# Row schedule of the gathered top-16 choices around the dense gate round

A Trainium2 kernel in raw Bass, reviewed for correctness before it was run.

## The reference

~~~python
import math
import jax, jax.numpy as jnp
from jax import lax
import numpy as np
D_MODEL = 1024
BATCH = 1
SEQ = 512
DEPTH = 1
MIX_WIDTH = D_MODEL
SGU_WIDTH = MIX_WIDTH // 2
SGU_HEADS = 4
SGU_HEAD_DIM = SGU_WIDTH // SGU_HEADS
SGU_CHUNK = 128
RET_WIDTH = MIX_WIDTH - SGU_WIDTH
RET_HEADS = 4
RET_HEAD_DIM = RET_WIDTH // RET_HEADS
RET_CHUNK = 128
ROPE_BASE = 10000.0
IN_WIDTH = 2 * SGU_WIDTH + 4 * RET_WIDTH
IN_SPLITS = (SGU_WIDTH, 2 * SGU_WIDTH, 2 * SGU_WIDTH + RET_WIDTH,
             2 * SGU_WIDTH + 2 * RET_WIDTH, 2 * SGU_WIDTH + 3 * RET_WIDTH)
PEER_HEADS = 8
PEER_N_KEYS = 128
PEER_N_EXPERTS = PEER_N_KEYS * PEER_N_KEYS
PEER_TOPK = 16
PEER_QUERY_DIM = 256
PEER_KEY_DIM = PEER_QUERY_DIM // 2
PEER_TOKEN_BLOCK = 128
LN_EPS = 1e-5
GN_EPS = 1e-5
DEEPNORM_ALPHA = (2.0 * DEPTH) ** 0.25
DEEPNORM_BETA = (8.0 * DEPTH) ** -0.25
kernel_name = "hybrid_sgu_retention_peer_deepnorm"
def _layer_norm(x, w, b):
    xf = x.astype(jnp.float32)
    mu = xf.mean(-1, keepdims=True)
    var = jnp.square(xf - mu).mean(-1, keepdims=True)
    return ((xf - mu) * lax.rsqrt(var + LN_EPS) * w + b).astype(x.dtype)
def _rotary(x):
    s, dh = x.shape[1], x.shape[-1]
    half = dh // 2
    inv = ROPE_BASE ** (-jnp.arange(half, dtype=jnp.float32) / half)
    ang = jnp.arange(s, dtype=jnp.float32)[:, None] * inv[None, :]
    cos = jnp.cos(ang)[:, None, :]
    sin = jnp.sin(ang)[:, None, :]
    x1, x2 = x[..., :half], x[..., half:]
    return jnp.concatenate([x1 * cos - x2 * sin, x1 * sin + x2 * cos], -1).astype(x.dtype)
def _spatial_gating_group(u, v, ln_w, ln_b, w_s, b_s):
    u = jax.nn.gelu(u, approximate=False)
    v = _layer_norm(jax.nn.gelu(v, approximate=False), ln_w, ln_b)
    b, s, w = v.shape
    c = s // SGU_CHUNK
    vr = v.reshape(b, c, SGU_CHUNK, SGU_HEADS, SGU_HEAD_DIM)
    mixed = jnp.einsum('hlm,bcmhd->bclhd', w_s, vr) + b_s.T[None, None, :, :, None]
    return u * mixed.reshape(b, s, w).astype(u.dtype)
def _retention_one_direction(q, k, v, log_g, include_diag):
    b, h, s, dk = q.shape
    dv = v.shape[-1]
    L = RET_CHUNK
    c = s // L
    q = q.reshape(b, h, c, L, dk)
    k = k.reshape(b, h, c, L, dk)
    v = v.reshape(b, h, c, L, dv)
    pos = jnp.arange(L, dtype=jnp.float32)
    diff = pos[:, None] - pos[None, :]
    mask = (diff >= 0) if include_diag else (diff > 0)
    decay = jnp.where(mask[None], jnp.exp(jnp.maximum(diff, 0.0)[None] * log_g[:, None, None]), 0.0)
    scores = jnp.einsum('bhcld,bhcmd->bhclm', q, k) * decay[None, :, None]
    o_inner = jnp.einsum('bhclm,bhcmv->bhclv', scores, v)
    k_w = jnp.exp((L - 1 - pos)[None, :] * log_g[:, None])
    chunk_state = jnp.einsum('bhcld,bhclv->bhcdv', k * k_w[None, :, None, :, None], v)
    g_chunk = jnp.exp(L * log_g)[:, None, None]
    def step(state, s_c):
        return g_chunk * state + s_c, state
    _, prev = lax.scan(step, jnp.zeros_like(chunk_state[:, :, 0]), jnp.moveaxis(chunk_state, 2, 0))
    prev = jnp.moveaxis(prev, 0, 2)
    q_w = jnp.exp((pos + 1.0)[None, :] * log_g[:, None])
    o_cross = jnp.einsum('bhcld,bhcdv->bhclv', q * q_w[None, :, None, :, None], prev)
    return (o_inner + o_cross).reshape(b, h, s, dv)
def _retention_group(q, k, v, g, decay_fwd, decay_bwd, gn_w):
    b, s, _ = q.shape
    out_dtype = q.dtype
    q = _rotary(q.reshape(b, s, RET_HEADS, RET_HEAD_DIM))
    k = _rotary(k.reshape(b, s, RET_HEADS, RET_HEAD_DIM)) * (RET_HEAD_DIM ** -0.5)
    v = v.reshape(b, s, RET_HEADS, RET_HEAD_DIM)
    q, k, v = (t.transpose(0, 2, 1, 3) for t in (q, k, v))
    lg_f = jax.nn.log_sigmoid(decay_fwd.astype(jnp.float32))
    lg_b = jax.nn.log_sigmoid(decay_bwd.astype(jnp.float32))
    o_f = _retention_one_direction(q, k, v, lg_f, True)
    flip = lambda t: jnp.flip(t, axis=2)
    o_b = flip(_retention_one_direction(flip(q), flip(k), flip(v), lg_b, False))
    o = (o_f + o_b).transpose(0, 2, 1, 3).astype(jnp.float32)
    mu = o.mean(-1, keepdims=True)
    var = jnp.square(o - mu).mean(-1, keepdims=True)
    on = ((o - mu) * lax.rsqrt(var + GN_EPS)).reshape(b, s, RET_WIDTH) * gn_w
    return (jax.nn.silu(g.astype(jnp.float32)) * on).astype(out_dtype)
def _peer(h, w_q, sub_keys, u_tab, v_tab):
    b, s, d = h.shape
    q = (h @ w_q).reshape(b, s, PEER_HEADS, 2, PEER_KEY_DIM)
    scores = jnp.einsum('bshpd,hpnd->bshpn', q, sub_keys)
    top_s, top_i = lax.top_k(scores, PEER_TOPK)
    cand_s = top_s[..., 0, :, None] + top_s[..., 1, None, :]
    cand_i = top_i[..., 0, :, None] * PEER_N_KEYS + top_i[..., 1, None, :]
    cand_s = cand_s.reshape(b, s, PEER_HEADS, PEER_TOPK * PEER_TOPK)
    cand_i = cand_i.reshape(b, s, PEER_HEADS, PEER_TOPK * PEER_TOPK)
    best_s, best_pos = lax.top_k(cand_s, PEER_TOPK)
    expert_idx = jnp.take_along_axis(cand_i, best_pos, axis=-1)
    gates = jax.nn.softmax(best_s.astype(jnp.float32), axis=-1)
    n_blocks = (b * s) // PEER_TOKEN_BLOCK
    n_sel = PEER_HEADS * PEER_TOPK
    xb = h.reshape(n_blocks, PEER_TOKEN_BLOCK, d)
    ib = expert_idx.reshape(n_blocks, PEER_TOKEN_BLOCK, n_sel)
    gb = gates.reshape(n_blocks, PEER_TOKEN_BLOCK, n_sel).astype(h.dtype)
    def block(args):
        xt, it, gt = args
        act = jax.nn.gelu(jnp.einsum('td,ted->te', xt, u_tab[it]), approximate=False)
        return jnp.einsum('te,ted->td', gt * act, v_tab[it])
    out = lax.map(block, (xb, ib, gb))
    return out.reshape(b, s, d)
def setup_inputs(seed: int = 0) -> dict:
    key = jax.random.key(seed)
    ks = jax.random.split(key, 20)
    f32 = jnp.float32
    nrm = lambda k, shape, scale: jax.random.normal(k, shape, f32) * scale
    base_decay = jnp.asarray(np.log(2.0 ** (5.0 + np.arange(RET_HEADS)) - 1.0), f32)
    return {
        "x": jax.random.normal(ks[0], (BATCH, SEQ, D_MODEL), f32),
        "w_in": nrm(ks[1], (DEPTH, D_MODEL, IN_WIDTH), D_MODEL ** -0.5),
        "sgu_ln_w": 1.0 + nrm(ks[2], (DEPTH, SGU_WIDTH), 0.02),
        "sgu_ln_b": nrm(ks[3], (DEPTH, SGU_WIDTH), 0.02),
        "sgu_w_s": nrm(ks[4], (DEPTH, SGU_HEADS, SGU_CHUNK, SGU_CHUNK), SGU_CHUNK ** -0.5),
        "sgu_b": 1.0 + nrm(ks[5], (DEPTH, SGU_HEADS, SGU_CHUNK), 0.02),
        "ret_decay_fwd": base_decay[None] + nrm(ks[6], (DEPTH, RET_HEADS), 0.05),
        "ret_decay_bwd": base_decay[None] + nrm(ks[7], (DEPTH, RET_HEADS), 0.05),
        "ret_gn_w": 1.0 + nrm(ks[8], (DEPTH, RET_WIDTH), 0.02),
        "w_out": nrm(ks[9], (DEPTH, MIX_WIDTH, D_MODEL), DEEPNORM_BETA * MIX_WIDTH ** -0.5),
        "ln1_w": 1.0 + nrm(ks[10], (DEPTH, D_MODEL), 0.02),
        "ln1_b": nrm(ks[11], (DEPTH, D_MODEL), 0.02),
        "peer_w_q": nrm(ks[12], (DEPTH, D_MODEL, PEER_HEADS * PEER_QUERY_DIM), D_MODEL ** -0.5),
        "peer_sub_keys": nrm(ks[13], (DEPTH, PEER_HEADS, 2, PEER_N_KEYS, PEER_KEY_DIM), PEER_KEY_DIM ** -0.5),
        "peer_u": nrm(ks[14], (DEPTH, PEER_N_EXPERTS, D_MODEL), D_MODEL ** -0.5),
        "peer_v": nrm(ks[15], (DEPTH, PEER_N_EXPERTS, D_MODEL), DEEPNORM_BETA),
        "ln2_w": 1.0 + nrm(ks[16], (DEPTH, D_MODEL), 0.02),
        "ln2_b": nrm(ks[17], (DEPTH, D_MODEL), 0.02),
    }
def reference(x, w_in, sgu_ln_w, sgu_ln_b, sgu_w_s, sgu_b, ret_decay_fwd, ret_decay_bwd, ret_gn_w,
              w_out, ln1_w, ln1_b, peer_w_q, peer_sub_keys, peer_u, peer_v, ln2_w, ln2_b):
    for l in range(DEPTH):
        proj = x @ w_in[l]
        a_u, a_v, r_q, r_k, r_v, r_g = jnp.split(proj, IN_SPLITS, axis=-1)
        a_out = _spatial_gating_group(a_u, a_v, sgu_ln_w[l], sgu_ln_b[l], sgu_w_s[l], sgu_b[l])
        r_out = _retention_group(r_q, r_k, r_v, r_g, ret_decay_fwd[l], ret_decay_bwd[l], ret_gn_w[l])
        mixed = jnp.concatenate([a_out, r_out], axis=-1) @ w_out[l]
        h = _layer_norm(DEEPNORM_ALPHA * x + mixed, ln1_w[l], ln1_b[l])
        ffn = _peer(h, peer_w_q[l], peer_sub_keys[l], peer_u[l], peer_v[l])
        x = _layer_norm(DEEPNORM_ALPHA * h + ffn, ln2_w[l], ln2_b[l])
    return x
_drawn_inputs = setup_inputs
def setup_inputs(seed=0):
    import zlib
    import numpy as np
    out = dict(_drawn_inputs(seed))
    spreads = {}
    factors = {'sgu_ln_w': 3.209,
     'sgu_ln_b': 3.275,
     'sgu_b': 3.139,
     'ret_gn_w': 3.358,
     'ln2_w': 2.855,
     'ln2_b': 2.874}
    for name, (base, spread) in spreads.items():
        noise = np.random.default_rng([zlib.crc32(name.encode()), seed]).standard_normal(out[name].shape)
        drawn = base * np.exp(spread * noise) if base else spread * noise
        out[name] = __import__('jax').numpy.asarray(drawn.astype(out[name].dtype))
    for name, factor in factors.items():
        out[name] = (out[name] * factor).astype(out[name].dtype)
    return out
~~~

## The kernel before

This version produced NaN or inf:

~~~text
NonfiniteError: pieces has 1024 nonfinite elements, 3.125%
~~~

Parts that the change does not touch are left out, as marked.

~~~python
import numpy as np
import concourse.bass as bass
from concourse import mybir
from contextlib import ExitStack
P = 128
SEQ, D = 512, 1024
NT = SEQ // P
KC = D // P
GW = 512
HEADS = 4
PH, TOPK, NK = 8, 16, 128
RING = 6
TILE0 = 4
ZSTAT_ROW = 272
GATHERED = 2
GUNITS = GATHERED * PH
DENSE = (NT - GATHERED) * P
HALF = NK // 2
DPAIRS = 4
FILL = list(range(16, HALF)) + list(range(16))
ROWS = GUNITS * TOPK
GROUPS = DENSE // 8
LAG = 2 * TOPK
EARLY = 6
EARLY_STEP = 16 * EARLY // GROUPS
LATE = HALF // 2 - EARLY
ROUND_ROW = 84
FIRST_ROWS = 3
CHOICES_ROW = 24
QUARTER = HALF // 2
TEAMS = DENSE // 16
SPREAD = ((1, 0), (1, 1))
def team_rows(r, s):
    first = {(0, 1): ROUND_ROW + 1, (1, 0): ROUND_ROW + 31, (1, 1): ROUND_ROW + 61}[r, s]
    return [first + m * 15 // 8 for m in range(TEAMS)]
def teams_after(n):
    return [(r, s, m) for r, s in SPREAD for m, row in enumerate(team_rows(r, s)) if row == n]
def products_after(n):
    return [k for k in range(HALF // 2) if n == team_rows(1, 1)[0] + (k + 2) * 15 // 8]
def sequence(r, n):
    if n < HALF:
        return n if r == 0 else HALF + n - 2 * LATE if n >= 2 * LATE else 2 * HALF + 2 * EARLY + n
    return 2 * HALF * r + n + (2 * EARLY if r == 0 else 0)
SEQUENCE = sorted((sequence(r, n), r, n) for r in range(2) for n in range(0, 2 * HALF, 2))
def chosen_before(n):
    units = []
    if n % TOPK == 2 and n // TOPK + 2 < GUNITS:
        units.append(n // TOPK + 2)
    if n >= CHOICES_ROW and (n - CHOICES_ROW) % 2 == 0 and (n - CHOICES_ROW) // 2 < DENSE // P * PH:
        units.append(GUNITS + (n - CHOICES_ROW) // 2)
    return units
BATCH = 4
WIDE = 4
PAIRS = WIDE * TOPK + (TOPK - WIDE) * WIDE
HEAD_ORDER = list(range(TILE0, PH)) + list(range(TILE0))
ALPHA = 2.0 ** 0.25
EPS = 1e-5
SCALE = float(P) ** -0.5
STRIP = 2 * SEQ - P
NEG = -3.0e38
PIECES = 2
GATE_SCALE = 2.0 ** 14
GV, GU, GQ, GK, GRV, GG = range(6)
GROUP_COL = {GV: 512, GU: 0, GQ: 1024, GK: 1536, GRV: 2048, GG: 2560}
WRING = 4
WPART = 4
def static_jobs():
    jobs = []
    def add(kind, *arg, by):
        jobs.append((kind, arg, by))
    def split(g, *parts):
        for c in parts:
            jobs.append(("split", (g, c), None))
    def transposed(t):
        add("xT", t, 0, by="dve")
        add("xT", t, 1, by="dve")
    transposed(0)
    split(GV, 0)
    transposed(1)
    split(GV, 1, 2, 3)
    for t in range(NT):
        add("gv", t, by="act")
        if t + 2 < NT:
            transposed(t + 2)
        if t in (1, 2):
            split(GU, 2 * (t - 1), 2 * (t - 1) + 1)
    add("wsT", by="act")
    for q in range(4):
        add("keysT", q, by="dve")
    for c in range(4):
        add("gu", c, by="act")
        if c < 2:
            split(GQ, 2 * c, 2 * c + 1)
    for h in range(HEADS):
        add("mix", h, by="dve")
    for i in range(2 * NT):
        w, t = divmod(i, NT)
        add("qk", w, t, by="dve")
        if i:
            add("qkT", *divmod(i - 1, NT), by="act")
        if t in (1, 2):
            split(GK + w, 2 * t - 2, 2 * t - 1)
    for t in range(NT):
        add("rv", t, by="act")
        if t == 0:
            add("qkT", 1, NT - 1, by="act")
        if t < 2:
            split(GG, 2 * t, 2 * t + 1)
    def score(h):
        for m in range(NT):
            add("score", h, m, by="dve")
    score(0)
    add("rg", 0, by="act")
    score(1)
    add("rg", 1, by="act")
    add("read", 0, by="dve")
    add("rg", 2, by="act")
    add("rg", 3, by="act")
    score(2)
    add("read", 1, by="dve")
    score(3)
    jobs.append(("norm", (1,), None))
    add("read", 2, by="dve")
    add("read", 3, by="dve")
    jobs.append(("norm", (3,), None))
    add("outA", 0, 0, by="dve")
    add("outA", 0, 1, by="dve")
    for h in range(HEADS):
        add("rT", h, by="act")
    front = len(jobs)
    for kind, *arg in (("out", 0, 0), ("out", 0, 1), ("outA", 1, 0), ("hT", 0, 0), ("hT", 0, 1),
                       ("query0", 0), ("keys0", 0), ("query0", 1), ("keys0", 1), ("outA", 1, 1),
                       ("out", 1, 0), ("out", 1, 1), ("out", 2, 0), ("out", 2, 1), ("query0", 2), ("keys0", 2),
                       ("out", 3, 0), ("out", 3, 1), ("query0", 3), ("keys0", 3),
                       ("hT", 1, 0), ("hT", 1, 1), ("hT", 2, 0), ("hT", 2, 1), ("hT", 3, 0), ("hT", 3, 1)):
        add(kind, *arg, by="dve" if kind in ("out", "outA") else "act")
    for t in range(GATHERED):
        jobs.append(("scale", (t,), None))
    for n in range(PH):
        if n == 4:
            jobs.append(("gelu", (0,), None))
        add("query", n, 0, by="act")
        if n:
            add("keys", n - 1, 0, by="act")
        add("query", n, 1, by="act")
        if n:
            add("keys", n - 1, 1, by="act")
    add("keys", PH - 1, 0, by="act")
    add("keys", PH - 1, 1, by="act")
    during = {(0, 2): 1, (0, 12): 2, (0, 26): 3, (1, 5): 8, (1, 12): 9, (1, 21): 10}
    def dense_first_half(r):
        for n in range(LATE if r == 1 else HALF // 2):
            if r == 1 and n < TEAMS:
                add("team", 1, 1, n, by="act")
                if n + 1 < TEAMS:
                    jobs.append(("onehot", (1, n + 1), None))
            add("act", r, n, by="act" if r == 0 else "dve")
            if (r, n) in during:
                jobs.append(("gelu", (during[r, n],), None))
            if (r, n) == (0, 21):
                jobs.append(("gates", (), None))
            if (r, n) == (0, 29):
                add("selT", 0, by="act")
                add("selT", 1, by="act")
    def gate_round():
        waiting = []
        for n in range(GROUPS):
            jobs.append(("half", (n,), None))
            while waiting and waiting[0] <= EARLY_STEP * (n - 1):
                add("act", 1, LATE + waiting.pop(0) // 16 - 1, by="dve")
            add("gate", n, by="dve")
            jobs.append(("early", (n,), None))
            if EARLY_STEP * (n + 1) // 16 > EARLY_STEP * n // 16:
                waiting.append(EARLY_STEP * (n + 1) // 16 * 16)
        for done in waiting:
            add("act", 1, LATE + done // 16 - 1, by="dve")
    def dense_second_half(r, units):
        for u in units:
            jobs.append(("gelu", (u,), None))
        if r == 0:
            jobs.append(("onehot", (0, 0), None))
        for n in range(HALF):
            if r == 0 and n >= QUARTER + 1 and (n - QUARTER) % 2:
                m = (n - QUARTER) // 2
                add("team", 1, 0, m, by="act")
                jobs.append(("onehot", divmod(m + 1, TEAMS), None))
                if m in between:
                    jobs.append(("gelu", (between[m],), None))
            jobs.append(("expert", (r, n), None))
    between = {1: 6, 9: 7}
    dense_first_half(0)
    gate_round()
    dense_second_half(0, range(4, 6))
    dense_first_half(1)
    dense_second_half(1, range(11, GUNITS))
    placed, used, n_front, n_score, n_late = [], [0] * 8, 0, 0, 0
    scoring = late = False
    for i, (kind, arg, by) in enumerate(jobs):
        if kind in ("split", "norm", "scale", "gelu", "gates", "expert", "onehot", "half", "early"):
            placed.append((kind, arg, by, None, None))
            continue
        if kind == "out" and arg[0] < 2:
            b, n = next((b, n) for k, a, _, b, n in placed if k == "outA" and a == arg)
            placed.append((kind, arg, by, b, n))
            continue
        scoring = scoring or kind == "score"
        b = n_front % 8
        n_front += 1
        late = late or kind == "outA"
        if kind == "outA":
            b = 2 * arg[0] + arg[1]
        elif kind == "read":
            b = 4 + arg[0]
        elif kind == "gate":
            b = 4 + arg[0] % 2
        elif kind == "act" and arg[0] == 1 and arg[1] >= LATE:
            b = 6 + arg[1] % 2
        elif scoring and not late:
            b = n_score % 4
            n_score += 1
        elif late:
            b = 4 + n_late % 4
            n_late += 1
        placed.append((kind, arg, by, b, used[b]))
        used[b] += 1
    return placed, used, front
def layer(nc, x, w_in, sgu_ln_w, sgu_ln_b, sgu_w_s, sgu_b, decay_fwd, decay_bwd, gn_w, w_out, ln1_w, ln1_b,
          w_q, sub_keys, peer_u, peer_v, ln2_w, ln2_b, rope, u_pairs, v_pairs, out):
    f32, i32 = mybir.dt.float32, mybir.dt.int32
    u32 = mybir.dt.uint32
    f32r = mybir.dt.float32r
    bf16 = mybir.dt.bfloat16
    f16 = mybir.dt.float16
    ALU, ACT = mybir.AluOpType, mybir.ActivationFunctionType
    AX = mybir.AxisListType
    JOBS, USED, FRONT = static_jobs()
    BANK = {(kind,) + arg: (b, n) for kind, arg, _, b, n in JOBS}
    TEAM = [("team",) + rs + (m,) for rs in SPREAD for m in range(TEAMS)]
    TEAM0 = {rs: k * TEAMS for k, rs in enumerate(SPREAD)}
    ctx = ExitStack()
    with ctx:
        def sb(name, shape, dt=f32):
            return ctx.enter_context(nc.sbuf_tensor(name, shape, dt))
        def sem(name):
            return ctx.enter_context(nc.semaphore(name))
        def parts(name, shape):
            with nc.sbuf_tensor(name, shape, f32r) as view:
# ... lines 248 to 270 left out
        S = pool_mem[:, 0:8192]
# ... lines 272 to 275 left out
        X = pool_mem[:, 4096:20480].rearrange("p (i n) -> p i n", i=HALF)
# ... lines 277 to 328 left out
        pick = sb("pick", [P, 2, TOPK])
        best = sb("best", [P, GUNITS, TOPK])
        idx = sb("idx", [P, GUNITS, TOPK], i32)
        negmax = sb("negmax", [P, GUNITS])
        esum = sb("esum", [P, GUNITS])
        rsum = sb("rsum", [P, GUNITS])
        dots = sb("dots", [P, 4, TOPK])
        wgt = sb("wgt", [P, 2, TOPK])
# ... lines 337 to 346 left out
        ps = ctx.enter_context(nc.psum_tensor("ps", [P, 8, 512], f32))
# ... lines 348 to 404 left out
        def _(sp):
# ... lines 406 to 445 left out
            def load_pair(p):
# ... lines 447 to 453 left out
                elif p >= DPAIRS:
                    _, r0, n0 = SEQUENCE[p - DPAIRS]
                    if n0 >= HALF:
                        sp.wait_ge(s_vblkd, r0 * HALF + n0 - HALF + 2)
                    else:
                        bank, used_ = BANK["act", r0, n0 // 2]
                        sp.wait_ge(full[bank], used_ + 1)
                if n < HALF:
                    src = u_pairs[(r * HALF + (FILL[n] if r == 0 else n)) // 2]
                else:
                    src = v_pairs[(r * HALF + n - HALF) // 2]
                sp.dma_start(dring[p % DPAIRS], src).then_inc(s_blk[p % DPAIRS], 16)
# ... lines 466 to 528 left out
        def _(act):
            A = nc.scalar
# ... lines 531 to 539 left out
            for kind, arg, by, b, n in JOBS:
# ... lines 541 to 578 left out
                if kind == "split":
# ... lines 580 to 583 left out
                    continue
                if by != "act" and kind not in ("xT", "act"):
                    continue
                act.wait_ge(full[b], n + 1)
# ... lines 588 to 633 left out
                elif kind == "query":
                    n_, p = arg
                    t0 = 0 if HEAD_ORDER[n_] >= TILE0 else 1
                    copy(qh[:, n_ % 2, p, t0 * P:], bank[:, t0 * P:]).then_inc(free[b], 1)
                    A.drain().then_inc(s_qh, 1)
                elif kind == "keys":
                    n_, p = arg
                    h = HEAD_ORDER[n_]
                    t0 = 0 if h >= TILE0 else 1
                    copy(S4[:, t0:, 2 * h + p, :], bank4[:, t0:, :]).then_inc(free[b], 1)
                    A.drain().then_inc(s_sc, 1)
# ... lines 645 to 698 left out
        def _(dve):
            V = nc.vector
            fence = V.drain
            def rstd(var, n, post=None):
# ... lines 703 to 714 left out
                for _ in range(3):
                    fence()
                    if n == 1:
                        V.scalar_tensor_tensor(a, r, neg_half, r, ALU.mult, ALU.mult)
                    else:
                        V.tensor_tensor(a, r, r, ALU.mult)
                        fence()
# ... lines 722 to 726 left out
            def layer_norm(z, w, b, done=None, known=0):
# ... lines 728 to 734 left out
                for i in range(n):
# ... lines 736 to 738 left out
                    last = V.scalar_tensor_tensor(z[:, c], z[:, c], r, b[:, c], ALU.mult, ALU.add)
                    if done is not None and i < n - 1:
                        last.then_inc(done, 1)
                return last
# ... lines 743 to 871 left out
            def first_norm(t, known=0):
                fence()
                layer_norm(xh[:, t * D:(t + 1) * D], lnp[:, 0, :], lnp[:, 1, :], s_h, known).then_inc(s_h, 1)
            def top16(src, values, index, spare):
                V.max(values[:, 0:8], src)
                fence()
                V.max_index(index[:, 0:8], values[:, 0:8], src)
                V.match_replace(spare, values[:, 0:8], src, NEG)
                fence()
                V.max(values[:, 8:16], spare)
                fence()
                V.max_index(index[:, 8:16], values[:, 8:16], spare)
            def choose(scores, values, slot, pruned):
                cand = work[:, 0:PAIRS if pruned else 256]
                spare = work[:, 256:512]
                for p in range(2):
                    top16(scores[:, p, :], top[:, p, :], topi[:, slot, p, :], spare[:, p * NK:(p + 1) * NK])
                fence()
                for a0, a1, width in ((0, WIDE, TOPK), (WIDE, TOPK, WIDE)) if pruned else ((0, TOPK, TOPK),):
                    c = a0 * TOPK
                    a = top[:, 0, a0:a1].unsqueeze(2).broadcast_to([P, a1 - a0, width])
# ... lines 893 to 895 left out
                fence()
                top16(cand, values, pos[:, slot, :], spare[:, 0:cand.shape[-1]])
                fence()
            def positions():
# ... lines 900 to 938 left out
            def choose_gathered(u):
# ... lines 940 to 942 left out
                elif t == 0:
                    dve.wait_ge(s_sc, 2 * (h - TILE0) + 2)
                else:
                    dve.wait_ge(s_sc, 2 * PH)
                choose(S4[:, t, 2 * h:2 * h + 2, :], best[:, u, :], BATCH, False)
# ... lines 948 to 1103 left out
            for n in range(ROWS + LAG):
                for c in chosen_before(n) if n < ROWS else ():
                    if c < GUNITS:
                        choose_gathered(c)
                    else:
                        choose_dense(c - GUNITS)
                if n == 54:
                    dense_offsets()
                if n == 67:
                    dense_gates()
                if n == ROUND_ROW:
                    dve.wait_ge(s_selT, 2)
                    gate_pieces()
# ... lines 1117 to 1141 left out
        def _(pe):
            T = nc.tensor
# ... lines 1144 to 1147 left out
            def project(dst, g, first, x_of, w_of, x_left=True):
                xs, ws = (lambda k: x_of(xhi4, k), lambda k: x_of(xlo, k)), (w_hi(g), w_lo(g))
                for n, (xp, wp) in enumerate(((0, 0), (1, 0), (0, 1))):
                    for k in range(KC):
                        if first and k % (KC // WPART) == 0 and n != 1:
# ... lines 1153 to 1155 left out
                            elif g == GV:
                                pe.wait_ge(s_gvlo, c + 1)
                            else:
                                pe.wait_ge(s_wlo, WPART * (g - 1) + c + 1)
                        a, b_ = xs[xp](k), w_of(ws[wp], k)
                        last = T.matmul(dst, *((a, b_) if x_left else (b_, a)),
                                        start=(n == 0 and k == 0), stop=(n == 2 and k == KC - 1))
                return last
# ... lines 1164 to 1174 left out
            for kind, arg, by, b, n in JOBS:
# ... lines 1176 to 1191 left out
                if kind == "expert":
# ... lines 1193 to 1207 left out
                    continue
                if n and not (kind == "out" and arg[0] < 2):
                    pe.wait_ge(free[b], n)
                bank = ps[:, b, :]
# ... lines 1212 to 1256 left out
                elif kind in ("rv", "rg"):
                    t = arg[0]
                    last = project_tokens(bank, GRV if kind == "rv" else GG, t)
                    used = t == NT - 1
                elif kind == "score":
# ... lines 1262 to 1319 left out
                elif kind == "query":
                    i_, p = arg
                    n_ = TILE0 + i_
                    t0 = 0 if HEAD_ORDER[i_] >= TILE0 else 1
                    if p == 0:
                        pe.wait_ge(s_wq[n_ % 2], 16 * (n_ // 2 + 1))
# ... lines 1326 to 1331 left out
                elif kind == "keys":
                    i_, p = arg
                    h = HEAD_ORDER[i_]
                    pe.wait_ge(s_qh, 2 * i_ + p + 1)
                    for t in range(0 if h >= TILE0 else 1, NT):
                        last = T.matmul(bank4[:, t, :], qh[:, i_ % 2, p, t * P:(t + 1) * P],
                                        keysT[:, 2 * h + p, :], start=True, stop=True)
# ... lines 1339 to 1367 left out
                elif kind == "team":
                    r, s, m = arg
                    g = TEAM0[r, s] + m
                    for t in range(16):
                        hot = ohj[:, g % 2] if t < 8 else ohl
                        if t == 0:
                            pe.wait_ge(s_oh, GROUPS + g + 1)
# ... lines 1375 to 1390 left out
_INS = ["x", "w_in", "sgu_ln_w", "sgu_ln_b", "sgu_w_s", "sgu_b", "ret_decay_fwd", "ret_decay_bwd", "ret_gn_w",
        "w_out", "ln1_w", "ln1_b", "peer_w_q", "peer_sub_keys", "peer_u", "peer_v", "ln2_w", "ln2_b"]
def kernel(**inputs):
# ... lines 1394 to 1399 left out
    for name in _INS:
        a = _np.ascontiguousarray(inputs[name])
        arrays[f"in_{name}_dram"] = a
        args.append(nc.dram_tensor(f"in_{name}_dram", a.shape, _mybir.dt.from_np(a.dtype), kind="ExternalInput").ap())
# ... lines 1404 to 1409 left out
    args.append(nc.dram_tensor("rope_dram", table.shape, _mybir.dt.float32, kind="ExternalInput").ap())
    blocks = _np.ascontiguousarray(inputs["peer_u"][0].reshape(NK, NK, KC, P).transpose(0, 3, 2, 1))
    pairs = (blocks, inputs["peer_v"][0].reshape(NK, NK, D))
    for name, table in zip(("u_pairs_dram", "v_pairs_dram"), pairs):
        table = _np.ascontiguousarray(table.reshape(HALF, 2, P, D).transpose(0, 2, 1, 3).reshape(HALF, P, 2 * D))
        arrays[name] = table
        args.append(nc.dram_tensor(name, table.shape, _mybir.dt.float32, kind="ExternalInput").ap())
    out = nc.dram_tensor("out_dram", (1, SEQ, D), _mybir.dt.float32, kind="ExternalOutput").ap()
# ... lines 1418 to 1421 left out
~~~

## The change

The Vector engine's row loop interleaves the per-head top-16 choices for the gathered tiles with the dense tiles' gate preparation. The change adds a table, `LATER_CHOICES`, that takes unit 7 out of its regular place at row 82 and puts it at row 85, one row after `ROUND_ROW`. The stretch between `dense_gates()` at row 67 and `gate_pieces()` at row 84 then holds no choice, so the shared choice scratch stays untouched until the gate pieces are made. Unit 7's experts are first needed at row 112, so the later choice still leaves time for its gathers.

~~~diff
--- before.py
+++ after.py
@@ -26,8 +26,9 @@
 LATE = HALF // 2 - EARLY
 ROUND_ROW = 84
 FIRST_ROWS = 3
 CHOICES_ROW = 24
+LATER_CHOICES = {ROUND_ROW + 1: 7}
 QUARTER = HALF // 2
 TEAMS = DENSE // 16
 SPREAD = ((1, 0), (1, 1))
 def team_rows(r, s):
@@ -42,10 +43,10 @@
         return n if r == 0 else HALF + n - 2 * LATE if n >= 2 * LATE else 2 * HALF + 2 * EARLY + n
     return 2 * HALF * r + n + (2 * EARLY if r == 0 else 0)
 SEQUENCE = sorted((sequence(r, n), r, n) for r in range(2) for n in range(0, 2 * HALF, 2))
 def chosen_before(n):
-    units = []
-    if n % TOPK == 2 and n // TOPK + 2 < GUNITS:
+    units = [LATER_CHOICES[n]] if n in LATER_CHOICES else []
+    if n % TOPK == 2 and n // TOPK + 2 < GUNITS and n // TOPK + 2 not in LATER_CHOICES.values():
         units.append(n // TOPK + 2)
     if n >= CHOICES_ROW and (n - CHOICES_ROW) % 2 == 0 and (n - CHOICES_ROW) // 2 < DENSE // P * PH:
         units.append(GUNITS + (n - CHOICES_ROW) // 2)
     return units
~~~

## The check

The check is the build for the chip, then a run in the instruction-level simulator with its race detector on. The run must end, and the outputs must be finite and agree with the reference within bounds. The ways it can end:

A. it passes
B. a data race: two accesses to the same memory (SBUF, PSUM or DRAM) that nothing orders, a PSUM bank conflict among them
C. a semaphore race: a wait that different increments can meet, or an increment or clear that is not ordered with a wait and can change what the wait sees
D. deadlock or hang: instructions wait on each other for ever, whether the build finds the cycle, the simulator stops, or the run times out
E. NaN or inf turns up in an output or on the way
F. wrong values: finite, but they differ from the reference by more than the check allows
G. a read of memory that was never written or still holds another tile's data, or an access out of bounds
H. the build refuses the kernel: no space, an operand or instruction that the hardware rules do not allow, or a check of the builder such as low-precision accumulation
I. the chip stops the program with an error

## The review, before the run

**Schedule arithmetic.** At n = 82, `n % TOPK == 2` and `n // TOPK + 2` is 7. Seven is in `LATER_CHOICES.values()`, so the row now yields nothing. At n = 85 the table yields `[7]`; 85 % 16 is 5, so no regular unit collides. Dense choices run at rows 24, 26, ..., 54 only. Each unit from 2 to 15 is still chosen exactly once, and the order stays 6 (row 66), 7 (row 85), 8 (row 98). A counting semaphore raised per choice therefore keeps its meaning. `ROUND_ROW` is defined above `LATER_CHOICES`, so the module loads.

**What the earlier NaN says.** 1024 of 32768 elements is 8 per partition in a [128, 256] view. A gathered choice is unpruned, so `cand` is 256 wide and `spare = work[:, 256:512]` is 256 wide. `match_replace` leaves exactly eight `NEG` = -3e38 in each row there. These are finite in fp32 and overflow when narrowed to f16. A pruned dense choice would instead leave eight in the 112-wide part and eight more from `p = 1`.

The count therefore points at a gathered choice writing scratch that holds the dense gates, or their transpose, before `gate_pieces()` reads them. The only choice between rows 67 and 84 was unit 7 at row 82. The change removes exactly that one. The aliasing itself is in lines not shown, so this is an inference.

**Order after the move.** Choices precede the `ROUND_ROW` branch within a row, so row 84 would have been wrong for the moved choice; row 85 is right. Row 84 runs `dve.wait_ge(s_selT, 2)` and then `gate_pieces()`, both before the choice in program order. The wait covers both `selT` jobs, so PE transposes and ACT copies are behind it. Inside `choose`, the first write to `spare` follows `V.max` and a `fence()`, which drains the reads of `gate_pieces()`.

**Inputs of the late choice.** Unit 7 is tile 0, head 7. It waits `s_sc >= 2 * (7 - TILE0) + 2` = 8, met long before. It reads `S4[:, 0, 14:16]`, columns 1792 to 2047 of `pool_mem`. `X` starts at column 4096, so dense activations do not touch it.

**Consumers.** Unit 7's rows are 112 to 127. With `RING = 6` its first gather goes out around row 106, about 20 rows after the choice. Its `gelu` is `between[9]`, after the gate round. DVE needs nothing from unit 7 at rows 84 or 85, so no wait cycle is visible.

**Scratch during the round.** Choices at rows 98, 114 and later already rewrite `work`, `top`, `topi[:, BATCH]` and `pos[:, BATCH]`. The team rows start at 115, so `pieces` and the index data must live outside `work` for this design to work at all. The new exposure is only rows 85 to 97.

**Least trust.** The hidden views of `pool_mem` deserve the least. Tile 0's scores used to be dead after row 82 and now live to row 85. If one-hot buffers of the gate round were laid over columns 0 to 2047, ACT could write them after `gate_pieces()` while the choice reads scores. That would be a race or wrong experts for unit 7. Data for the first gate groups held in `work` between rows 84 and 97 would break the same way. Neither appears in the visible code. Later stages were also not reached by the failing run.

Numerics are otherwise unchanged: the same choice runs on the same scores.

Chances: A 0.66, B 0.10, C 0.02, D 0.04, E 0.05, F 0.09, G 0.02, H 0.01, I 0.01.

Forecast: A

## The result

The version passed the check. It also gave the right result on a Trainium2 chip.

## Why

**What the two runs decide.** Before the change the check stopped with `pieces has 1024 nonfinite elements, 3.125%`. After it the run passed, and the only difference is where unit 7 is chosen. The choice at row 82 was therefore involved in the nonfinite values, and with it at row 85 the check passes.

**The count fits the choice scratch.** 1024 is 3.125% of 32768, which is 8 per partition if the data spreads as [128, 256]. A gathered choice calls `choose(..., False)`, so `cand` is 256 wide. Its last `top16` rewrites all of `work[:, 256:512]` through `V.match_replace(spare, values[:, 0:8], src, NEG)`, which leaves eight entries of -3.0e38 per partition. A pruned choice is 112 wide (`PAIRS` = 64 + 48). It leaves eight there and eight more in the second key half, at least sixteen in all. So the number points at an unpruned choice.

**The window is now empty.** `dense_gates()` runs at row 67, and `gate_pieces()` runs at row 84 after `dve.wait_ge(s_selT, 2)`. Regular gathered choices fall on rows 2, 18, 34, 50, 66, 82, 98 and so on. Dense choices fall on even rows 24 to 54. Only row 82 lay between 67 and 84, and `n // TOPK + 2 not in LATER_CHOICES.values()` removes it. Row 66 runs before `dense_gates()`.

**Row 85, not row 84.** The loop takes `for c in chosen_before(n)` before it tests `if n == ROUND_ROW`. A choice keyed to row 84 would still have run ahead of `gate_pieces()`, with the same scratch rewritten too early (not run). At row 85 `gate_pieces()` is already issued. In `top16` a `fence()` stands between the first `V.max` and the `match_replace` that writes `spare`, so the drain comes before that write.

**Units 2 to 15 are each chosen once and in order.** Unit 6 is at row 66, unit 7 at 85, unit 8 at 98. Without the exclusion in the second condition, unit 7 would have been chosen at row 82 as well, and the old overwrite would have stayed (not run). A row past 98 would have put unit 8 before unit 7, which any wait that counts choices could not tell apart (not run).

**The choice is still early enough.** Unit 7 covers rows 112 to 127. The lead falls from 30 rows to 27. Read as tile 0, head 7 (the line that splits a unit is not printed), its wait is `2 * (7 - TILE0) + 2` = 8 on `s_sc`, for scores copied before the dense phase, so the move adds no wait on anything from the gate round.

**The scores live three rows longer.** Unit 7 reads `S4[:, 0, 14:16]`. If `S4` views `S` in tile, key, column order, these are columns 1792 to 2047, clear of `X`, which starts at 4096. That no other view of `pool_mem` overwrites these scores before unit 7 reads them is not shown by a printed line; the passing run's agreement with the reference speaks for it.

**What is not settled.** The evidence does not show which buffer of the gate path shares `work`. It does not show whether the overwrite hit the dense gates themselves or something derived from them. It also does not show where the value became nonfinite: -3.0e38 times `GATE_SCALE` = 2^14 already overflows fp32, and a narrow float16 piece would overflow too.

## On a chip

The version gave the right result on a Trainium2 chip, so nothing is open for that run. A simulator pass alone does not show that same-engine reads see fresh data: the Trainium skill's page "VectorE: DVE Perf Modes" reports stale reads on silicon between consecutive Vector instructions with no semaphore, and here the code relies on its explicit `fence()` drains.

## The review in hindsight

The review forecast a pass, and the deciding step was reading the earlier error as a fingerprint: "`match_replace` leaves exactly eight `NEG` = -3e38 in each row". That singled out an unpruned choice, and the row arithmetic then found only one such choice between rows 67 and 84. Checking that choices precede the `ROUND_ROW` branch closed the next question, why row 85 and not 84.

One sentence is right about the numbers but does not settle where the overflow came: "These are finite in fp32 and overflow when narrowed to f16." The dtype of `pieces` is not printed, and `GATE_SCALE = 2.0 ** 14` gives a second way to overflow, in fp32 itself. The conclusion does not depend on which it was.

The place named as least trusted, the life of the scores and of `work` after row 84, could not be closed from printed lines. The review said so and left 0.34 for the other outcomes. The run closed it.

## What to carry to other kernels

When scratch is shared between a repeated step and a value that must survive for a while, list every call of the step by its loop index and check that none falls between the value's write and its last read. Check the order of statements within the boundary trip too, since a step keyed to the same trip may run before the reader. The count of bad elements in an error can point to the writer: here eight per partition matched one `match_replace` over an unpruned choice. After moving a call later, check that its inputs still live, that units keep their order, and that the consumer's trip is still ahead.
